# A change to a kernel

A Trainium2 kernel in raw Bass. Each change is traced through the code before it is run; then its result is given, and at the end why.

## The inputs

From the reference program:

~~~python
D_MODEL = 1024
BATCH = 1
SEQ = 512
DEPTH = 1
LRU_WIDTH = 1024
LRU_BLOCKS = 16
LRU_BLOCK_W = LRU_WIDTH // LRU_BLOCKS
CONV_WIDTH = 4
LRU_C = 8.0
HEAD_DIM = 64
N_Q_HEADS = 16
N_KV_HEADS = 4
Q_PER_KV = N_Q_HEADS // N_KV_HEADS
ATTN_WIDTH = N_Q_HEADS * HEAD_DIM
KV_WIDTH = N_KV_HEADS * HEAD_DIM
WINDOW = 128
BLOCK = 128
ROPE_THETA = 10000.0
D_FF = 2816
MACARON_SCALE = 0.5
NORM_EPS = 1e-6
MASK_VALUE = -1e30
IN_WIDTH = 2 * LRU_WIDTH + ATTN_WIDTH + 2 * KV_WIDTH + 2 * D_MODEL
IN_SPLITS = (
    LRU_WIDTH,
    2 * LRU_WIDTH,
    2 * LRU_WIDTH + ATTN_WIDTH,
    2 * LRU_WIDTH + ATTN_WIDTH + KV_WIDTH,
    2 * LRU_WIDTH + ATTN_WIDTH + 2 * KV_WIDTH,
    2 * LRU_WIDTH + ATTN_WIDTH + 2 * KV_WIDTH + D_MODEL,
)
DEPTH_2 = 2
GRID_W = 64
CTX_LEN = 256
N_EVEN = (DEPTH_2 + 1) // 2
N_ODD = DEPTH_2 // 2
EPS = 1e-6
FOURIER_GROUPS = 4
FOURIER_GROUP_DIM = 128
FOURIER_WIDTH = FOURIER_GROUPS * FOURIER_GROUP_DIM
CONV_GROUPS = 4
CONV_WIDTH_2 = 512
CONV_K = 3
def setup_inputs(seed=0):
    out = dict(first_inputs(seed))
    for name, value in second_inputs(seed + 1).items():
        if name != "x":
            out[name + "_2"] = value
    return out
def setup_inputs(seed=0):
    import zlib
    import numpy as np
    out = dict(_drawn_inputs(seed))
    spreads = {}
    factors = {'lru_b_a': 8.0,
     'lru_b_x': 8.0,
     'attn_sinks': 4.373,
     'ffn2_post_g': 2.977,
     'ctx_2': 4.66,
     'b_mod_2': 4.467,
     'norm_mix_g_2': 6.726,
     'norm_ffn_g_2': 35.295,
     'q_norm_g_2': 64.0,
     'k_norm_g_2': 64.0,
     'sink_logit_2': 8.0,
     'b_router_g_2': 64.0,
     'b_router_e_2': 64.0}
    for name, (base, spread) in spreads.items():
        noise = np.random.default_rng([zlib.crc32(name.encode()), seed]).standard_normal(out[name].shape)
        drawn = base * np.exp(spread * noise) if base else spread * noise
        out[name] = __import__('jax').numpy.asarray(drawn.astype(out[name].dtype))
    for name, factor in factors.items():
        out[name] = (out[name] * factor).astype(out[name].dtype)
    return out
~~~

## The kernel

This version passes the check below. Parts that the changes do not touch are left out, as marked.

~~~python
from contextlib import ExitStack
import numpy as np
import concourse.bass as bass
from concourse import mybir
F32 = mybir.dt.float32
F32R = mybir.dt.float32r
I32 = mybir.dt.int32
U32 = mybir.dt.uint32
ACT = mybir.ActivationFunctionType
ALU = mybir.AluOpType
AX = mybir.AxisListType
P = 128
D = 1024
KT = D // P
S = 512
C = 256
SC = S + C
FF = 2816
FT = FF // P
HD = 64
# ... lines 21 to 23 left out
NE = 32
NG = 4
EF = 512
MB = 64
NBMAX = -(-2 * SC // MB) + NE
TABW = NBMAX + 1
CONV1 = 4
LRU_C = 8.0
SLOT = FT * P
# ... lines 33 to 37 left out
ROUTE = NG + NE
TT = SC // P
LT = S // P
# ... lines 41 to 51 left out
def dense_plan():
    rounds, loads, plan, at = 1, 0, {}, {"w": 0, "d": 0}
    for name, chunks, n in DENSE:
        kind = "d" if name.startswith("down") else "w"
# ... lines 56 to 59 left out
VECS = [("ffn1_pre_g", 8), ("ffn1_post_g", 8), ("mix_pre_g", 8), ("mix_post_g", 8), ("ffn2_pre_g", 8),
        ("ffn2_post_g", 8), ("conv_w", 32), ("conv_b", 8), ("lru_b_a", 8), ("lru_b_x", 8), ("lru_lambda", 8),
        ("norm_mix", 16), ("norm_ffn", 16), ("conv_w2", 12), ("q_g", 1), ("k_g", 1), ("cond", 16), ("b_mod", 192),
# ... lines 63 to 69 stand in the diff
    for name, n in fields:
        out[name] = (at, n)
# ... lines 72 to 76 left out
def program(nc, d):
    ctx = ExitStack()
    with ctx:
        def sb(name, shape, dt=F32):
            return ctx.enter_context(nc.sbuf_tensor(name, shape, dt))
# ... lines 82 to 85 left out
        with ExitStack() as plain:
            def shared(name, n):
                return plain.enter_context(nc.sbuf_tensor(name, [P, n], F32))
            slot = [shared(f"slot{s}", SLOT) for s in range(2)]
# ... lines 90 to 112 left out
        tmp = sb("tmp", [P, 4, S])
        def vec(name):
            a, n = VEC_AT[name]
            return vecs[:, a:a + n]
        def const(name):
            a, n = CONST_AT[name]
            return consts[:, a:a + n]
        def part(at, shape):
            n = int(np.prod(shape))
            assert at + n <= BIG, (at, shape)
            v = big[:, at:at + n]
            names = "abcd"[:len(shape)]
            return v.rearrange(f"p ({' '.join(names)}) -> p {' '.join(names)}",
                               **{c: x for c, x in zip(names, shape)}) if len(shape) > 1 else v
        ident, ones = const("ident"), const("ones")
        u1 = ar_u[:, 0:KT * S].rearrange("p (k t) -> p k t", k=KT)
        u2 = ar_u[:, :].rearrange("p (k t) -> p k t", k=KT)
# ... lines 130 to 143 left out
        qt2 = part(0, [KT, S])
        kt2 = part(KT * S, [2, SC])
        v2 = part(KT * S + 2 * SC, [TT, C])
# ... lines 147 to 161 left out
        m0 = 6 * 2048
        xg = part(m0, [D])
        xT = part(m0 + D, [KT, MB])
        hsil = part(m0 + 2 * D, [EF])
        hmul = part(m0 + 2 * D + EF, [EF])
        hT = part(m0 + 3 * D, [EF // P, MB])
# ... lines 168 to 173 stand in the diff
        gsel = part(rt + 240, [TT, NG])
        ecand = part(rt + 264, [TT, NE])
        elog = part(rt + 456, [TT, NE])
        oh = [part(rt + 648 + 192 * n, [TT, NE]) for n in range(2)]
        both = part(rt + 1032, [TT, NE])
        rank = part(rt + 1224, [TT, NE])
        over = part(rt + 1416, [TT, NE])
        wr = part(rt + 1608, [KT, ROUTE])
        scal = part(rt + 1896, [12, TT])
        nbb = part(rt + 1968, [P])
# ... lines 184 to 191 stand in the diff
        exp_i = sb("exp_i", [1, TABW + 1], I32)
        bank = [ctx.enter_context(nc.psum_tensor(f"bank{i}", [P, 512], F32)) for i in range(8)]
        loaded = sem("loaded")
        lru_loaded, dft_loaded, wr_loaded = sem("lru_loaded"), sem("dft_loaded"), sem("wr_loaded")
        wload = [sem(f"wload{s}") for s in range(2)]
        full = [sem(f"full{j}") for j in range(4)]
        free = [sem(f"free{j}") for j in range(4)]
# ... lines 199 to 209 left out
        rope_full, rope_free, rope_ready = sem("rope_full"), sem("rope_free"), sem("rope_ready")
        qsq_ready, qsum_full, qstd_ready, qn_ready = (sem(n) for n in ("qsq_ready", "qsum_full", "qstd_ready", "qn_ready"))
        q_staged, s_full, s_evac, max_ready = (sem(n) for n in ("q_staged", "s_full", "s_evac", "max_ready"))
        exp_ready, t_full, t_evac = (sem(n) for n in ("exp_ready", "t_full", "t_evac"))
        o_full, y_norm, turn_full, o_evac = (sem(n) for n in ("o_full", "y_norm", "turn_full", "o_evac"))
# ... lines 215 to 223 stand in the diff
        mdone = [[sem(f"mdone{c}_{l}") for c in range(2)] for l in range(2)]
# ... lines 225 to 245 left out
        def att_schedule(eng, order, last):
# ... lines 247 to 254 left out
            for m in range(UNITS, UNITS + last):
# ... lines 256 to 261 stand in the diff
            return at + sum(att_groups(second, x % LT)[1] for x in range(m)) + per_round * i
# ... lines 263 to 265 left out
        def _(sp):
            for dst, src in ((consts[:, :], d["consts"]), (vecs[:, :], d["vecs"]), (lat[:, :, :], d["x"])):
                sp.dma_start(dst, src).then_inc(loaded, 16)
            def load_mod(n):
                sp.wait_ge(mod_full, n + 1)
                sp.dma_start(mslot, d["wm"][bass.ds(n, 1)].rearrange("a p n -> (a p) n")).then_inc(mod_load, 16)
            def stream(name, its, mod=None):
                r0, l0, c0 = plan[name]
                with sp.Fori(0, its) as i:
                    for s in range(2):
                        sp.wait_ge(full[2 * s + 1], r0 + i)
                        sp.dma_start(slot[s][:, 0:CHUNK],
                                     d["w"][bass.ds(c0 + 2 * i + s, 1)].rearrange("a p n -> (a p) n")).then_inc(wload[s], 16)
                        if mod is not None:
                            load_mod(2 * mod + s + 2 * i)
            def stream_down(name):
                r0, l0, c0 = plan[name]
# ... lines 283 to 360 left out
        def _(pe):
# ... lines 362 to 374 left out
                    mm = nc.tensor.matmul(bank[6][:, 2 * t:2 * t + 2], mrow[:, t * P:(t + 1) * P], const("quads"), start=True, stop=True)
# ... lines 376 to 459 left out
            def normed(n, k):
                if n:
                    pe.wait_ge(u_ready, KT * (n - 1) + k + 1)
# ... lines 463 to 473 left out
            def attend(second, u0, qs, sm, pT, yo, kt, v):
# ... lines 475 to 490 left out
                def spread(i, m, late=False):
# ... lines 492 to 494 left out
                    for g in range(2, groups) if late else range(min(groups, 2)):
                        at = groups_before(second, 0, m) + g
                        pe.wait_ge(t_evac, groups_before(second, i, m) + g + 1)
                        for x in range(4 * g, min(4 * g + 4, 2 * per)):
                            tr = nc.tensor.transpose(bank[4 + at % 2][:, (x % 4) * P:(x % 4 + 1) * P],
# ... lines 500 to 503 left out
                def values(i, m):
                    n, kv = m % LT, m // LT
                    lo, hi, _ = att_tiles(second, n)
                    per, groups = att_groups(second, n)
                    pe.wait_ge(t_evac, groups_before(second, i, m) + groups + 2)
                    pe.wait_ge(y_norm, u0 + m + 1 + 8 * i)
                    pe.wait_ge(o_evac, u0 + m + 1 + 8 * i)
                    for s in range(2):
                        for x in range(per):
                            tile = lo + x if x < hi - lo else LT + x - (hi - lo)
                            mm = nc.tensor.matmul(bank[6 + m % 2][:, s * HD:(s + 1) * HD],
                                                  pT[:, m % 2, (s * per + x) * P:(s * per + x + 1) * P],
                                                  v[:, tile, (2 * kv + s) * HD:(2 * kv + s + 1) * HD],
                                                  start=(x == 0), stop=(x == per - 1))
                    mm.then_inc(o_full, 1)
                def turn(i, m):
# ... lines 520 to 550 stand in the diff
                pe.wait_ge(q["nblk"], l + 1)
                nc.tensor.matmul(bank[5][:, 0:NE], nbb[0:NE, :], const("tri_lt")[0:NE, :], start=True, stop=True)
                nc.tensor.matmul(bank[6][0:NE, 0:2], const("tri_le")[0:NE, :], nbb[0:NE, 0:2], start=True, stop=True)
# ... lines 554 to 559 stand in the diff
                    nc.tensor.matmul(bank[2][:, 0:MB], xg[lo, 0:D:KT], ident[lo, lo], start=True, stop=True)
                    for k in range(1, KT):
                        tr = nc.tensor.transpose(bank[2][:, k * MB:(k + 1) * MB], xg[lo, k:D:KT], ident[lo, lo])
                    tr.then_inc(q["xt_full"], 1)
                def up(b, first=False):
                    pe.wait_ge(q["xt_ready"], b + 1)
                    if not first:
                        pe.wait_ge(q["h_ready"], b)
                    for c in range(2):
                        pe.wait_ge(mload[l][c], 16 * (b + 1))
                        pe.wait_ge(mload[l][2 + c], 16 * (b + 1))
                        for k in range(4):
                            flags = dict(start=(c == 0 and k == 0), stop=(c == 1 and k == 3))
                            ga = nc.tensor.matmul(bank[0][lo, :], xT[:, 4 * c + k, :], wslot[c][:, k * EF:(k + 1) * EF], **flags)
                            if k == 3:
                                ga.then_inc([mdone[l][0], q["gate_full"]][c], 1)
# ... lines 576 to 693 left out
            norm_sum(u2, context=True)
            moe_layer(0)
# ... lines 696 to 726 stand in the diff
            dense("wo", 2, lambda j, k: f[:, k, :])
            phase.end()
# ... lines 729 to 731 left out
        def _(act):
# ... lines 733 to 807 left out
            def attend(second, u0, qs, sm, pT, yo):
# ... lines 809 to 817 left out
                def copies(i, m):
                    per, groups = att_groups(second, m % LT)
                    for g in range(groups):
                        at = groups_before(second, 0, m) + g
                        w = min(4, 2 * per - 4 * g) * P
                        act.wait_ge(t_full, groups_before(second, i, m) + g + 1)
                        nc.scalar.activation(pT[:, m % 2, 4 * g * P:4 * g * P + w], bank[4 + at % 2][:, 0:w],
                                             ACT.Copy).then_inc(t_evac, 1)
                def outputs(i, m):
                    n, kv = m % LT, m // LT
                    act.wait_ge(turn_full, u0 + m + 3 + 8 * i)
                    nc.scalar.activation(f[:, bass.ds(4 * kv + i, 1), n * P:(n + 1) * P].rearrange("p a t -> p (a t)"),
                                         bank[6 + m % 2][:, P:2 * P], ACT.Copy).then_inc(o_evac, 1)
                att_schedule(act, [(2, copies), (4, outputs), (0, exps)], 4)
# ... lines 832 to 846 stand in the diff
                        act.wait_ge(q["h_ready"], b)
                    nc.scalar.activation(hsil[MB:2 * MB, :], bank[0][0:MB, :], ACT.Silu).then_inc(q["sg_ready"], 1)
                def copy_y(b, first=False):
# ... lines 850 to 852 left out
                    nc.scalar.activation(ysb, bank[4][:, :], ACT.Copy).then_inc(q["y_ready"], 1)
# ... lines 854 to 951 left out
            for g in range(4):
                if g > 0:
                    act.wait_ge(dft_full, g)
                for h in range(3):
                    act.wait_ge(ac_full, 3 * g + h + 1)
                    nc.scalar.activation(ac[:, 2 * h:2 * h + 2, :], bank[h][:, :], ACT.Copy).then_inc(ac_ready, 1)
                act.wait_ge(dft_full, g + 1)
                nc.scalar.activation(yt[:, g, 0:S], bank[3][:, :], ACT.Copy)
                nc.scalar.activation(yt[:, g, S:SC], bank[4][:, 0:C], ACT.Copy).then_inc(dft_evac, 1)
# ... lines 961 to 966 left out
            squares(cxt[:, :, :], u2, S, last=False)
# ... lines 968 to 989 stand in the diff
                nc.scalar.activation(tmp[:, 2 + x % 2, 0:n], bank[4][:, 0:n], ACT.Sqrt, bias=const("eps"),
                                     scale=1.0 / HD).then_inc(qstd_ready, 1)
# ... lines 992 to 999 left out
        def _(dve):
# ... lines 1001 to 1097 left out
            def rope(src, cos, sin, count0):
                for x, a in enumerate(src):
                    dve.wait_ge(rope_full, count0 + x + 1)
                    nc.vector.tensor_tensor(rs[:, 0:S], bank[6][:, :], sin, ALU.mult).then_inc(rope_free, 1)
                    nc.vector.tensor_tensor(a, a, cos, ALU.mult)
                    dve.drain()
                    nc.vector.tensor_tensor(a, a, rs[:, 0:S], ALU.add)
# ... lines 1105 to 1115 stand in the diff
                    nc.vector.tensor_reduce(dst, src, AX.X, op)
                    dve.drain()
# ... lines 1118 to 1124 left out
                    dve.drain()
                sc = lambda x: scal[:, x, 0:nt]
# ... lines 1127 to 1133 stand in the diff
                dve.drain().then_inc(q["gexp_in"], 1)
                dve.wait_ge(q["gexp"], l + 1)
# ... lines 1136 to 1171 left out
                nc.vector.tensor_scalar(cmpb[0:NE, 0:nthr], const("thr")[0:NE, 0:nthr], col[0:NE, 0:1], None, ALU.is_lt)
# ... lines 1173 to 1175 left out
                nc.vector.tensor_scalar(nbb[0:NE, :], ones[0:NE, :], col[0:NE, 1:2], None, ALU.mult)
                dve.drain().then_inc(q["nblk"], 1)
# ... lines 1178 to 1185 stand in the diff
                ovi = over[:, 0:nt, :].bitcast(I32)
                nc.vector.tensor_copy(ovi, rkv)
# ... lines 1188 to 1190 left out
                ovv = lg[:, 0:nt, 0:NE]
                nc.vector.tensor_copy(ovv, ovi)
                dve.drain()
# ... lines 1194 to 1215 stand in the diff
                def mul(b, first=False):
# ... lines 1217 to 1220 left out
                    nc.vector.tensor_tensor(hmul[MB:2 * MB, :], hsil[MB:2 * MB, :], bank[0][MB:2 * MB, :], ALU.mult).then_inc(q["h_ready"], 1)
                def copy_h(b):
                    dve.wait_ge(q["htp_full"], b + 1)
                    nc.vector.tensor_copy(hT, bank[6][:, 0:EF // P * MB]).then_inc(q["ht_ready"], 1)
# ... lines 1225 to 1358 left out
            def gated_add(name, l, its, context):
                r0 = plan[name][0]
                g1 = mod[:, l, 2, :, :].rearrange("p k c -> p (k c)")
                with dve.Fori(0, its) as i:
                    for j in range(4):
                        dve.wait_ge(full[j], r0 + 1 + i)
# ... lines 1365 to 1372 left out
                        nc.vector.scalar_tensor_tensor(xv, bank[j][:, 0:n], small[:, 64 + j:65 + j], xv, ALU.mult,
                                                       ALU.add).then_inc(free[j], 1)
            gated_add("even_out", 0, 4, True)
            phase.end()
# ... lines 1377 to 1392 stand in the diff
            gated_add("wo", 1, 2, False)
# ... lines 1394 to 1398 left out
        def _(pool):
            phase = Phase(pool)
            def attend(u0, qt, qs):
                with pool.Fori(0, ROUNDS) as i:
                    for m in range(UNITS):
                        n, kv = m % LT, m // LT
                        pool.wait_ge(s_full, u0 + m + 1 + 8 * i)
                        nc.gpsimd.tensor_copy(qs[:, kv, n * P:(n + 1) * P],
                                              qt[:, bass.ds(4 * kv + i, 1), n * P:(n + 1) * P].rearrange("p a t -> p (a t)")
# ... lines 1408 to 1430 stand in the diff
                        pool.wait_ge(q["xt_full"], b)
                    nc.gpsimd.tensor_copy(idx_u[:, :], tab_u[:, bass.ds(b, 1)])
                    pool.drain()
                    pool.indirect_dma_start(out=xg[0:MB, :], out_offset=None, in_=d["rows"][l],
                                            in_offset=bass.IndirectOffsetOnAxis(ap=idx_u[:, :], axis=0)).then_inc(q["gathered"], 16)
# ... lines 1436 to 1443 left out
                for t in range(nt):
                    if t > 0:
# ... lines 1446 to 1452 stand in the diff
                w0 = (n - 1) * FFN_PIECES
                def low(s, at, ring, count):
                    pool.wait_ge(wh_ready, count)
# ... lines 1456 to 1460 left out
                for k in range(KT):
                    pool.wait_ge(uh_ready, KT * (n - 1) + k + 1)
                    nc.gpsimd.tensor_tensor(u_low[:, k, :], tmp[:, k % 2, :], u_high[:, k, :].bitcast(F32), ALU.subtract).then_inc(u_ready, 1)
# ... lines 1464 to 1472 left out
                for T in range(KT):
                    for p in range(DOWN_PIECES):
                        if T > 0 or p > 1:
                            at, ring = down_piece(T, p)
# ... lines 1477 to 1501 left out
    return tiles(np.stack([w.reshape(D, n, P) for w in ws], 2).reshape(D, -1))
# ... lines 1503 to 1509 left out
    return np.ascontiguousarray(np.concatenate([named[n].reshape(P, w) for n, w in spec], 1))
# ... lines 1511 to 1513 left out
def constants():
# ... lines 1515 to 1528 left out
    axis = (p % HD) // half
# ... lines 1530 to 1533 left out
    out["gdesc"] = np.tile(np.arange(NG, 0, -1), (P, 1))
# ... lines 1535 to 1541 stand in the diff
    def pair(n):
        ang = 2 * np.pi * ((np.arange(n)[:, None] * np.arange(n)[None, :]) % n) / n
        return np.cos(ang) / np.sqrt(n), np.sin(ang) / np.sqrt(n)
    def rows(m):
# ... lines 1546 to 1549 left out
def kernel(**inputs):
# ... lines 1551 to 1577 left out
    named |= {"norm_mix": columns(x["norm_mix_g_2"]), "norm_ffn": columns(x["norm_ffn_g_2"]), "conv_w2": columns(x["conv_w_2"][0]),
              "q_g": np.tile(x["q_norm_g_2"][0], 2)[:, None], "k_g": np.tile(x["k_norm_g_2"][0], 2)[:, None],
# ... lines 1580 to 1589 left out
    nc = bacc.Bacc("TRN2", target_bir_lowering=False, num_devices=1)
    d = {n[3:]: nc.dram_tensor(n, v.shape, F32, kind="ExternalInput").ap() for n, v in arrays.items()}
# ... lines 1592 to 1598 stand in the diff
    return np.ascontiguousarray(out.transpose(2, 1, 0).reshape(1, S, D))
~~~

## The check

Each version is built for the chip and then run in the instruction-level simulator with its race detector on. The run must end, and the outputs must be finite and agree with the reference within bounds. A version can fail by a data race, a semaphore race, a deadlock, NaN or inf, wrong values, a read of memory that it has not written, or a refusal by the build. The simulator fills memory that was never written with NaN and refuses most reads of bytes that still belong to an earlier tile.

## Change 1, to the kernel above

~~~diff
--- before.py
+++ after.py
@@ -63,7 +63,7 @@
         ("sinks1", 16), ("sinks2", 16), ("route_b", 2 * TT * ROUTE)]
 CONSTS = [("ident", 128), ("ones", 128), ("swap1", 128), ("swap2", 128), ("headsum", 128), ("before", 128),
           ("mask1", 256), ("mask2", 384), ("cos1", S), ("sin1", S), ("cos2", S), ("sin2", S),
-          ("eps", 1), ("quads", 2), ("gdesc", NG), ("edesc", NE), ("tri_lt", NE), ("tri_le", NE), ("blocks", TABW), ("thr", 16)]
+          ("eps", 1), ("quads", 2), ("gdesc", NG), ("edesc", NE), ("tri_lt", NE), ("tri_le", NE), ("count", max(TABW, MB)), ("tok", TT), ("thr", 16)]
 DFT = [("cs_d", 2 * P), ("c_ctx", 2 * C), ("s_ctx", 2 * C), ("c_lat", 4 * S), ("s_lat", 4 * S)]
 def offsets(fields):
     at, out = 0, {}
@@ -168,6 +168,7 @@
         ysb = part(m0 + 3 * D + EF, [EF])
         yget = [part(m0 + 4 * D + EF + n * D, [D]) for n in range(2)]
         fsum = part(m0 + 6 * D + EF, [D])
+        row_bufs = [xg] + yget
         rt = m0 + 7 * D + EF
         lg = part(rt, [TT, ROUTE])
         ge = part(rt + 216, [TT, NG])
@@ -184,8 +185,10 @@
         cmpb = part(rt + 2096, [TABW + 1])
         col = part(rt + 2096 + TABW + 1, [8])
         pos_f = part(rt + 2200, [2, 2, TT])
-        pos_u = sb("pos_u", [P, 2, 2, TT], U32)
-        tok_u = sb("tok_u", [P, TT], U32)
+        place = part(rt + 2200 + 4 * TT, [2, TT])
+        at_place = part(m0 + 2 * D, [2 * TT, MB])
+        in_block = part(m0 + 2 * D + 2 * TT * MB, [2 * TT, TABW])
+        pos_u = sb("pos_u", [P, 2, TT], U32)
         tab_u = sb("tab_u", [MB, TABW], U32)
         zeros = sb("zeros", [P, ZERO])
         idx_u = sb("idx_u", [MB, 1], U32)
@@ -215,9 +218,9 @@
         ac_full, ac_ready, dft_full, dft_evac, conv_ready = (sem(n) for n in ("ac_full", "ac_ready", "dft_full", "dft_evac", "conv_ready"))
         mrg_ready = sem("mrg_ready")
         routing = {n: sem(n) for n in ("logits", "gexp_in", "gexp", "eexp_in", "eexp", "onehot", "counts", "nblk", "starts", "cmp",
-                                       "exp_row", "expert", "pos")}
+                                       "exp_row", "expert", "ranks", "tab_in", "tab_full", "table")}
         moe = [routing | {n: sem(f"{n}_{l}") for n in
-                          ("xt_tr", "xt_cp", "xt_out", "zeros", "scatter", "table", "gathered", "xt_full", "xt_ready", "gate_full",
+                          ("xt_tr", "xt_cp", "xt_out", "gathered", "xt_full", "xt_ready", "gate_full",
                            "up_full", "sg_ready", "h_ready", "htp_full", "ht_ready", "y_full", "y_ready", "y_written", "y_last", "got",
                            "sum_ready", "sum_tr", "sum_read", "w2_done")} for l in range(2)]
         mload = [[sem(f"mload{c}_{l}") for c in range(6)] for l in range(2)]
@@ -256,6 +259,9 @@
                 for delay, step in order:
                     if m - delay < UNITS:
                         step(*unit_at(ROUNDS - 1, m - delay))
+        HEAD_TILES = [qt2[:, x, :] for x in range(KT)] + [kt2[:, x, a:b] for x in range(2) for a, b in ((0, S), (S, SC))]
+        ROTATED = list(range(KT + 1)) + [KT + 2]
+        ROPE_LAG = 2
         def groups_before(second, i, m):
             per_round = 2 * sum(att_groups(second, n)[1] for n in range(LT))
             at = 2 * ROUNDS * LT if second else 0
@@ -520,31 +526,16 @@
                     pe.wait_ge(y_norm, u0 + m + 3 + 8 * i)
                     nc.tensor.transpose(bank[6 + m % 2][:, P:2 * P], yo[:, m % 2, :], ident).then_inc(turn_full, 1)
                 att_schedule(pe, [(2, spread), (0, scores), (2, spread_late), (3, values), (4, turn)], 4)
-            def rope(at, src, swap, count0):
-                for x, a in enumerate(src):
-                    pe.wait_ge(rope_free, count0 + x + 1)
-                    at(x)
-                    nc.tensor.matmul(bank[6][:, 0:a.shape[1]], swap, a, start=True, stop=True).then_inc(rope_full, 1)
             def moe_layer(l):
                 q, nt = moe[l], TILES_OF[l]
-                normed(8 + 2 * l, KT - 1)
-                for t in range(nt):
-                    if t > 0:
-                        pe.wait_ge(q["xt_cp"], 2 * t)
-                    for k in range(KT):
-                        tr = nc.tensor.transpose(bank[k // 4][:, (k % 4) * P:(k % 4 + 1) * P], u2[:, k, t * P:(t + 1) * P], ident)
-                    tr.then_inc(q["xt_tr"], 1)
                 pe.wait_ge(wr_loaded, 16 * (l + 1))
-                for t in range(nt):
-                    for k in range(KT):
-                        mm = nc.tensor.matmul(bank[2][:, t * ROUTE:(t + 1) * ROUTE], u2[:, k, t * P:(t + 1) * P], wr[:, k, :],
+                for k in range(KT):
+                    normed(8 + 2 * l, k)
+                    for t in range(nt):
+                        mm = nc.tensor.matmul(bank[2 + t][:, 0:ROUTE], u2[:, k, t * P:(t + 1) * P], wr[:, k, :],
                                               start=(k == 0), stop=(k == KT - 1))
                 mm.then_inc(q["logits"], 1)
                 pe.wait_ge(q["onehot"], l + 1)
-                for t in range(nt):
-                    for j in range(t + 1):
-                        nc.tensor.matmul(bank[3][:, t * NE:(t + 1) * NE], ones if j < t else const("before"), both[:, j, :],
-                                         start=(j == 0), stop=(j == t))
                 for j in range(nt):
                     mm = nc.tensor.matmul(bank[4][0:NE, 0:2], both[:, j, :], ones[:, 0:2], start=(j == 0), stop=(j == nt - 1))
                 mm.then_inc(q["counts"], 1)
@@ -554,6 +545,23 @@
                 nc.tensor.matmul(bank[7][0:2, TABW:TABW + 2], nbb[0:NE, 0:2], ones[0:NE, 0:2], start=True, stop=True).then_inc(q["starts"], 1)
                 pe.wait_ge(q["cmp"], l + 1)
                 nc.tensor.matmul(bank[6][0:2, 64:64 + TABW], ones[0:NE, 0:2], cmpb[0:NE, 0:TABW], start=True, stop=True).then_inc(q["exp_row"], 1)
+                for t in range(nt):
+                    for j in range(t + 1):
+                        mm = nc.tensor.matmul(bank[3][:, t * NE:(t + 1) * NE], ones if j < t else const("before"), both[:, j, :],
+                                         start=(j == 0), stop=(j == t))
+                mm.then_inc(q["ranks"], 1)
+                for t in range(nt):
+                    if t > 0:
+                        pe.wait_ge(q["xt_cp"], t)
+                    for k in range(KT):
+                        tr = nc.tensor.transpose(bank[k // 4][:, (k % 4) * P:(k % 4 + 1) * P], u2[:, k, t * P:(t + 1) * P], ident)
+                    tr.then_inc(q["xt_tr"], 1)
+                    if t == 2:
+                        pe.wait_ge(q["tab_in"], l + 1)
+                        for x in range(2 * nt):
+                            mm = nc.tensor.matmul(bank[2][0:MB, 0:TABW], at_place[:, x, :], in_block[:, x, :],
+                                                  start=(x == 0), stop=(x == 2 * nt - 1))
+                        mm.then_inc(q["tab_full"], 1)
                 lo, hi = slice(0, MB), slice(MB, 2 * MB)
                 def spread_x(b):
                     pe.wait_ge(q["gathered"], 16 * (b + 1))
@@ -696,31 +704,34 @@
             norm_sum(u2, context=True)
             dense("q2", 2, lambda j, k: u2[:, k, 0:S], norm=9)
             r0, l0, _ = plan["kv2"]
-            pe.wait_ge(wload[0], 16 * (l0 + 1))
-            for j in range(4):
-                pe.wait_ge(free[j], r0)
+            def keys(j):
                 a, n = ((0, S), (S, C))[j % 2]
                 for k in range(KT):
                     mm = nc.tensor.matmul(bank[j][:, 0:n], slot[0][:, (j // 2) * KT * P + k * P:(j // 2) * KT * P + (k + 1) * P],
                                           u2[:, k, a:a + n], start=(k == 0), stop=(k == KT - 1))
                 mm.then_inc(full[j], 1)
-            pe.wait_ge(wload[1], 16 * (l0 + 1))
-            for j in range(4):
-                pe.wait_ge(free[j], r0 + 1)
-                for t in ((0, 1), (2, 3), (4,), (5,))[j]:
+            def values(j):
+                for at, t in enumerate(((0, 1), (2, 3), (4,), (5,))[j]):
                     for k in range(KT):
-                        mm = nc.tensor.matmul(bank[j][:, (t % 2 if j < 2 else 0) * C:(t % 2 if j < 2 else 0) * C + C],
-                                              u2[:, k, t * P:(t + 1) * P], slot[1][:, k * C:(k + 1) * C],
+                        mm = nc.tensor.matmul(bank[j][:, at * C:(at + 1) * C], u2[:, k, t * P:(t + 1) * P], slot[1][:, k * C:(k + 1) * C],
                                               start=(k == 0), stop=(k == KT - 1))
                 mm.then_inc(full[j], 1)
-            for x in range(KT + 4):
-                pe.wait_ge(qsq_ready, x + 1)
-                if x > 0:
-                    pe.wait_ge(qstd_ready, x)
-                n = C if x in (KT + 1, KT + 3) else S
-                nc.tensor.matmul(bank[4][:, 0:n], const("headsum"), tmp[:, x % 2, 0:n], start=True, stop=True).then_inc(qsum_full, 1)
-            rope(lambda x: pe.wait_ge(qn_ready, x + 1 if x <= KT else KT + 3), [qt2[:, x, :] for x in range(KT)] + [kt2[:, x, 0:S] for x in range(2)],
-                 const("swap2"), 10)
+            for x in range(len(HEAD_TILES) + ROPE_LAG):
+                if x < 8:
+                    if x % 4 == 0:
+                        pe.wait_ge(wload[x // 4], 16 * (l0 + 1))
+                    pe.wait_ge(free[x % 4], r0 + x // 4)
+                    (keys, values)[x // 4](x % 4)
+                if x < len(HEAD_TILES):
+                    pe.wait_ge(qsq_ready, x + 1)
+                    if x > 0:
+                        pe.wait_ge(qstd_ready, x)
+                    n = HEAD_TILES[x].shape[1]
+                    nc.tensor.matmul(bank[4][:, 0:n], const("headsum"), tmp[:, x % 2, 0:n], start=True, stop=True).then_inc(qsum_full, 1)
+                if x - ROPE_LAG in ROTATED:
+                    pe.wait_ge(qn_ready, x - ROPE_LAG + 1)
+                    pe.wait_ge(rope_free, 10 + ROTATED.index(x - ROPE_LAG) + 1)
+                    nc.tensor.matmul(bank[6][:, :], const("swap2"), HEAD_TILES[x - ROPE_LAG], start=True, stop=True).then_inc(rope_full, 1)
             phase.end()
             attend(True, 32, *att_views(att2, 5 * P), kt2, v2)
             phase.end()
@@ -832,15 +843,19 @@
             def moe_layer(l):
                 q, nt = moe[l], TILES_OF[l]
                 act.dma_start(wr, d["wr"][l]).then_inc(wr_loaded, 16)
-                for t in range(nt):
-                    act.wait_ge(q["xt_tr"], t + 1)
-                    if t > 0:
-                        act.wait_ge(q["xt_out"], 16 * t)
-                    nc.scalar.activation(xg[:, 0:512], bank[0][:, :], ACT.Copy).then_inc(q["xt_cp"], 1)
                 act.wait_ge(q["gexp_in"], l + 1)
                 nc.scalar.activation(ge[:, 0:nt, :], ge[:, 0:nt, :], ACT.Exp).then_inc(q["gexp"], 1)
                 act.wait_ge(q["eexp_in"], l + 1)
                 nc.scalar.activation(scal[:, 5, 0:nt], scal[:, 4, 0:nt], ACT.Exp).then_inc(q["eexp"], 1)
+                for t in range(nt):
+                    row = row_bufs[t % len(row_bufs)]
+                    act.wait_ge(q["xt_tr"], t + 1)
+                    if t > 0 and t % len(row_bufs) == 0:
+                        act.wait_ge(q["xt_out"], 16 * t)
+                    nc.scalar.activation(row[:, 0:512], bank[0][:, :], ACT.Copy)
+                    nc.scalar.activation(row[:, 512:D], bank[1][:, :], ACT.Copy).then_inc(q["xt_cp"], 1)
+                    act.wait_ge(q["xt_cp"], t + 1)
+                    act.dma_start(d["rows"][l][t * P:(t + 1) * P, :], row).then_inc(q["xt_out"], 16)
                 def silu(b, first=False):
                     act.wait_ge(q["gate_full"], b + 1)
                     if not first:
@@ -968,22 +983,29 @@
             squares(lat[:, :, :], u2)
             std(context=True)
             evacuate("q2", 2, lambda x: qt2[:, bass.ds(x, 1), :].rearrange("p a t -> p (a t)"))
+            act.drain()
             r0 = plan["kv2"][0]
-            for j in range(4):
-                act.wait_ge(full[j], r0 + 1)
-                a, n = ((0, S), (S, C))[j % 2]
-                nc.scalar.activation(kt2[:, j // 2, a:a + n], bank[j][:, 0:n], ACT.Copy).then_inc(free[j], 1)
-            for j in range(4):
-                act.wait_ge(full[j], r0 + 2)
-                a, n = ((0, 2), (2, 2), (4, 1), (5, 1))[j]
-                nc.scalar.activation(v2[:, a:a + n, :], bank[j][:, 0:n * C], ACT.Copy).then_inc(free[j], 1)
-            act.drain()
-            heads = [qt2[:, x, :] for x in range(KT)] + [kt2[:, x, a:b] for x in range(2) for a, b in ((0, S), (S, SC))]
-            for x, a in enumerate(heads):
-                n = a.shape[1]
+            def head_squares(x):
                 if x > 1:
                     act.wait_ge(qsum_full, x - 1)
-                nc.scalar.activation(tmp[:, x % 2, 0:n], a, ACT.Square).then_inc(qsq_ready, 1)
+                if x == KT:
+                    act.drain()
+                nc.scalar.activation(tmp[:, x % 2, 0:HEAD_TILES[x].shape[1]], HEAD_TILES[x], ACT.Square).then_inc(qsq_ready, 1)
+            head_squares(0)
+            for x in range(len(HEAD_TILES)):
+                if x < 8:
+                    j = x % 4
+                    act.wait_ge(full[j], r0 + 1 + x // 4)
+                    if x < 4:
+                        a, n = ((0, S), (S, C))[j % 2]
+                        dst = kt2[:, j // 2, a:a + n]
+                    else:
+                        a, t = ((0, 2), (2, 2), (4, 1), (5, 1))[j]
+                        dst, n = v2[:, a:a + t, :], t * C
+                    nc.scalar.activation(dst, bank[j][:, 0:n], ACT.Copy).then_inc(free[j], 1)
+                if x + 1 < len(HEAD_TILES):
+                    head_squares(x + 1)
+                n = HEAD_TILES[x].shape[1]
                 act.wait_ge(qsum_full, x + 1)
                 if x > 1:
                     act.wait_ge(qn_ready, x - 1)
@@ -1105,11 +1127,6 @@
                     dve.drain()
             def moe_layer(l):
                 q, nt = moe[l], TILES_OF[l]
-                for t in range(nt):
-                    dve.wait_ge(q["xt_tr"], t + 1)
-                    if t > 0:
-                        dve.wait_ge(q["xt_out"], 16 * t)
-                    nc.vector.tensor_copy(xg[:, 512:D], bank[1][:, :]).then_inc(q["xt_cp"], 1)
                 def bc(x, n):
                     return x.unsqueeze(2).to_broadcast([P, x.shape[1], n])
                 def over_last(dst, src, op):
@@ -1127,7 +1144,8 @@
                 lgv, gev, gsv, elv, ecv = lg[:, 0:nt, :], ge[:, 0:nt, :], gsel[:, 0:nt, :], elog[:, 0:nt, :], ecand[:, 0:nt, :]
                 dve.wait_ge(q["logits"], l + 1)
                 rb = vec("route_b")[:, l * TT * ROUTE:l * TT * ROUTE + nt * ROUTE]
-                nc.vector.tensor_tensor(lgv.rearrange("p t r -> p (t r)"), bank[2][:, 0:nt * ROUTE], rb, ALU.add)
+                for t in range(nt):
+                    nc.vector.tensor_tensor(lgv[:, t, :], bank[2 + t][:, 0:ROUTE], rb[:, t * ROUTE:(t + 1) * ROUTE], ALU.add)
                 dve.drain()
                 over_last(sc(0), lgv[:, :, 0:NG], ALU.max)
                 nc.vector.tensor_tensor(gev, lgv[:, :, 0:NG], bc(sc(0), NG), ALU.subtract)
@@ -1178,8 +1196,13 @@
                 dve.wait_ge(q["starts"], l + 1)
                 nc.vector.tensor_copy(col[0:NE, 2:3], bank[6][0:NE, 0:1])
                 dve.drain()
-                nc.vector.tensor_scalar(cmpb[0:NE, 0:TABW], const("blocks")[0:NE, :], col[0:NE, 2:3], None, ALU.is_ge)
+                nc.vector.tensor_scalar(cmpb[0:NE, 0:TABW], const("count")[0:NE, 0:TABW], col[0:NE, 2:3], None, ALU.is_ge)
                 dve.drain().then_inc(q["cmp"], 1)
+                dve.wait_ge(q["exp_row"], l + 1)
+                nc.vector.tensor_scalar(exp_i[0:1, 0:TABW], bank[6][0:1, 64:64 + TABW], float(NE - 1), None, ALU.min)
+                nc.vector.tensor_scalar(exp_i[0:1, TABW:TABW + 1], bank[7][0:1, TABW:TABW + 1], -1.0, None, ALU.add)
+                dve.drain().then_inc(q["expert"], 1)
+                dve.wait_ge(q["ranks"], l + 1)
                 rkv = rank[:, 0:nt, :]
                 nc.vector.tensor_copy(rkv.rearrange("p t e -> p (t e)"), bank[3][:, 0:nt * NE])
                 dve.drain()
@@ -1194,22 +1217,28 @@
                 nc.vector.tensor_copy(nbb[:, 0:NE], bank[5][:, 0:NE])
                 dve.drain()
                 start = nbb[:, 0:NE].unsqueeze(1).to_broadcast([P, nt, NE])
-                nc.vector.scalar_tensor_tensor(ecv, rkv, float(TABW), start, ALU.mult, ALU.add)
+                nc.vector.tensor_tensor(ecv, ovv, start, ALU.add)
                 nc.vector.scalar_tensor_tensor(elv, start, float(MB), rkv, ALU.mult, ALU.add)
-                dve.drain()
-                nc.vector.scalar_tensor_tensor(ecv, ovv, 1.0 - MB * TABW, ecv, ALU.mult, ALU.add)
                 dve.drain()
                 for which, src in ((0, elv), (1, ecv)):
                     for x in range(2):
                         nc.vector.tensor_tensor(lg[:, 0:nt, 0:NE], oh[x][:, 0:nt, :], src, ALU.mult)
                         dve.drain()
                         over_last(pos_f[:, which, x, 0:nt], lg[:, 0:nt, 0:NE], ALU.add)
-                        nc.vector.tensor_copy(pos_u[:, which, x, 0:nt], pos_f[:, which, x, 0:nt])
-                dve.drain().then_inc(q["pos"], 1)
-                dve.wait_ge(q["exp_row"], l + 1)
-                nc.vector.tensor_scalar(exp_i[0:1, 0:TABW], bank[6][0:1, 64:64 + TABW], float(NE - 1), None, ALU.min)
-                nc.vector.tensor_scalar(exp_i[0:1, TABW:TABW + 1], bank[7][0:1, TABW:TABW + 1], -1.0, None, ALU.add)
-                dve.drain().then_inc(q["expert"], 1)
+                dve.drain()
+                blk, row = pos_f[:, 1, :, 0:nt], pos_f[:, 0, :, 0:nt]
+                nc.vector.tensor_copy(pos_u[:, :, 0:nt], row)
+                nc.vector.scalar_tensor_tensor(place[:, :, 0:nt], blk, -float(MB), row, ALU.mult, ALU.add)
+                dve.drain()
+                for t in range(nt):
+                    for x in range(2):
+                        nc.vector.tensor_scalar(at_place[:, 2 * t + x, :], const("count")[:, 0:MB], place[:, x, t:t + 1], None, ALU.is_equal)
+                        nc.vector.tensor_scalar(in_block[:, 2 * t + x, :], const("count")[:, 0:TABW], pos_f[:, 1, x, t:t + 1],
+                                                const("tok")[:, t:t + 1], ALU.is_equal, ALU.mult)
+                dve.drain().then_inc(q["tab_in"], 1)
+                dve.wait_ge(q["tab_full"], l + 1)
+                nc.vector.tensor_copy(tab_u[:, :], bank[2][0:MB, 0:TABW])
+                dve.drain().then_inc(q["table"], 1)
                 def copy_x(b):
                     dve.wait_ge(q["xt_full"], b + 1)
                     nc.vector.tensor_copy(xT, bank[2][:, :]).then_inc(q["xt_ready"], 1)
@@ -1377,16 +1406,17 @@
             mod_norm(0, 1, True)
             moe_layer(0)
             mod_norm(1, 0, True)
-            heads = [qt2[:, x, :] for x in range(KT)] + [kt2[:, x, a:b] for x in range(2) for a, b in ((0, S), (S, SC))]
-            for x, a in enumerate(heads):
-                n = a.shape[1]
-                dve.wait_ge(qstd_ready, x + 1)
-                nc.vector.reciprocal(tmp[:, 2 + x % 2, 0:n], tmp[:, 2 + x % 2, 0:n])
-                dve.drain()
-                nc.vector.scalar_tensor_tensor(a, a, vec("q_g") if x < KT else vec("k_g"), tmp[:, 2 + x % 2, 0:n], ALU.mult,
-                                               ALU.mult).then_inc(qn_ready, 1)
-            dve.drain()
-            rope([qt2[:, x, :] for x in range(KT)] + [kt2[:, x, 0:S] for x in range(2)], const("cos2"), const("sin2"), 10)
+            for x in range(len(HEAD_TILES) + ROPE_LAG):
+                if x < len(HEAD_TILES):
+                    a, n = HEAD_TILES[x], HEAD_TILES[x].shape[1]
+                    dve.wait_ge(qstd_ready, x + 1)
+                    nc.vector.reciprocal(tmp[:, 2 + x % 2, 0:n], tmp[:, 2 + x % 2, 0:n])
+                    dve.drain()
+                    nc.vector.scalar_tensor_tensor(a, a, vec("q_g") if x < KT else vec("k_g"), tmp[:, 2 + x % 2, 0:n], ALU.mult,
+                                                   ALU.mult).then_inc(qn_ready, 1)
+                    dve.drain()
+                if x - ROPE_LAG in ROTATED:
+                    rope([HEAD_TILES[x - ROPE_LAG]], const("cos2"), const("sin2"), 10 + ROTATED.index(x - ROPE_LAG))
             phase.end()
             attend(True, 32, *att_views(att2, 5 * P), vec("sinks2"), const("mask2"))
             phase.end()
@@ -1408,23 +1438,7 @@
                                               ).then_inc(q_staged, 1)
             def moe_layer(l):
                 q, nt = moe[l], TILES_OF[l]
-                table = d["table"][l]
-                nc.gpsimd.memset(tab_u[:, :], 0)
-                nc.gpsimd.iota(tok_u[:, :], pattern=[[P, TT]], base=0, channel_multiplier=1)
-                pool.drain()
-                pool.dma_start(table.rearrange("(p n) o -> p (n o)", n=TABW), tab_u[:, :]).then_inc(q["zeros"], 16)
-                for t in range(nt):
-                    pool.wait_ge(q["xt_cp"], 2 * (t + 1))
-                    pool.dma_start(d["rows"][l][t * P:(t + 1) * P, :], xg).then_inc(q["xt_out"], 16)
-                pool.wait_ge(q["zeros"], 16)
-                pool.wait_ge(q["pos"], l + 1)
-                for t in range(nt):
-                    for x in range(2):
-                        pool.indirect_dma_start(out=table, out_offset=bass.IndirectOffsetOnAxis(ap=pos_u[:, 1, x, t:t + 1], axis=0),
-                                                in_=tok_u[:, t:t + 1], in_offset=None).then_inc(q["scatter"], 16)
-                pool.wait_ge(q["scatter"], 32 * nt)
-                pool.dma_start(tab_u[:, :], table.rearrange("(p n) o -> p (n o)", n=TABW)).then_inc(q["table"], 16)
-                pool.wait_ge(q["table"], 16)
+                pool.wait_ge(q["table"], l + 1)
                 pool.wait_ge(q["xt_out"], 16 * nt)
                 def gather(b, first=False):
                     if not first:
@@ -1446,7 +1460,7 @@
                         pool.wait_ge(q["sum_ready"], t)
                     for x in range(2):
                         pool.indirect_dma_start(out=yget[x], out_offset=None, in_=d["yb"][l],
-                                                in_offset=bass.IndirectOffsetOnAxis(ap=pos_u[:, 0, x, t:t + 1], axis=0)
+                                                in_offset=bass.IndirectOffsetOnAxis(ap=pos_u[:, x, t:t + 1], axis=0)
                                                 ).then_inc(q["got"], 16)
                 phase.end()
             def ffn(n):
@@ -1535,7 +1549,8 @@
     out["edesc"] = np.tile(np.arange(NE, 0, -1), (P, 1))
     e = np.arange(NE)
     out["tri_lt"], out["tri_le"] = np.tile(e[:, None] < e, (P // NE, 1)), np.tile(e[:, None] <= e, (P // NE, 1))
-    out["blocks"] = np.tile(np.arange(TABW), (P, 1))
+    out["count"] = np.tile(np.arange(max(TABW, MB)), (P, 1))
+    out["tok"] = p[:, None] + P * np.arange(TT)
     out["thr"] = np.tile(MB * np.arange(16), (P, 1))
     return fields({k: np.asarray(v, np.float32) for k, v in out.items()}, CONSTS)
 def fourier():
@@ -1592,7 +1607,6 @@
     d["out"] = nc.dram_tensor("out", (P, KT, S), F32, kind="ExternalOutput").ap()
     d["rows"] = [nc.dram_tensor(f"rows{l}", (t, D), F32, kind="Internal").ap() for l, t in enumerate((SC, S))]
     d["yb"] = [nc.dram_tensor(f"yb{l}", (NBMAX * MB, D), F32, kind="Internal").ap() for l in range(2)]
-    d["table"] = [nc.dram_tensor(f"table{l}", (MB * TABW, 1), U32, kind="Internal").ap() for l in range(2)]
     program(nc, d)
     r = run_bass_kernel_spmd(nc, [arrays], core_ids=[0])
     out = np.asarray(r.results[0]["out"])
~~~

### Trace

1. Hunks in order.
- `blocks` becomes `count` (width 64) plus `tok`.
- `row_bufs = [xg, yget[0], yget[1]]`.
- New `place`, `at_place`, `in_block`; `pos_u` becomes [P,2,TT].
- Semaphores `ranks`, `tab_in`, `tab_full`, `table` are shared over layers; `pos`, `zeros`, `scatter` go.
- `HEAD_TILES`, `ROTATED`, `ROPE_LAG`.
- PE MoE: logits go k-outer into `bank[2+t]`; ranks (bank 3) and row transposes (banks 0, 1) move after `exp_row`; a table matmul writes bank 2.
- PE layer 2: keys, values, headsum (bank 4) and rope (bank 6) interleave.
- ACT copies both row halves and issues the `rows` DMA on `xt_out`; ACT and DVE layer 2 interleave.
- DVE builds the one-hot operands and `tab_u`.
- Pool loses the memset, iota, zeros DMA, row DMAs and scatter; host constants change.

2. Layout. NBMAX = 1536/64 + 32 = 56, TABW = 57. `at_place` spans m0+2048..m0+2816 and `in_block` m0+2816..m0+3500. `xg` ends at m0+1024 and `yget` spans m0+4608..m0+6656, so the row buffers are disjoint from both. The new views alias `hsil`, `hmul` and `hT`, whose writers follow `gathered`, which follows `table`, which follows `tab_full`. `place` takes rt+2224..2236, directly after the 24 words of `pos_f`; `part` asserts against `BIG`, whose value is left out. PE rope removal: no remaining printed PE line calls `rope`; the left-out lines cannot be checked.

3. Logits. Layer 0, nt = 6: banks 2..7, one accumulation group per bank, columns 0:36. The Trainium skill, "PSUM — Partial Sum Buffer", says a first matmul clears the written bits over the bank that holds its output, so the six interleaved groups do not disturb each other. DVE reads after `logits`, which rides on the last matmul; the same page says matmuls complete in program order. The later writes to banks 3..7 follow `onehot`, which DVE raises after those reads. Are earlier readers of banks 2..7 ordered before k = 0? PE waits only `normed(8+2l, k)`, that is `u_ready`. The norm lines are left out, so this stays open.

4. Routing order on DVE. Bank 6 columns 64:121 are read after `exp_row`, bank 3 after `ranks`, bank 5 after `starts`. During these reads PE writes bank 3 (before `ranks`) and banks 0, 1 only. The last write to banks 6 and 7 is the `exp_row` matmul. No bank is shared between two engines at once here.

5. Table values. `ecv` = `ovv` + `start` is the block number, `elv` = 64·start + rank is the row, and `place` = row − 64·block. The old index was 57·rank + start + ovv·(1 − 64·57) = 57·place + block, which is the same cell [place, block]. The matmul sums `at_place[p, m] · in_block[p, b]` over p and the 12 slices; each cell holds one token id below 768, or zero, as the memset gave. Writers before the first read: DVE writes slices 0..2nt−1, drains, raises `tab_in`. PE waits `tab_in >= l+1` at t = 2, reached for nt = 6 and nt = 4. Output [64, 57] fp32 fits one bank. Whether the build accepts the odd free size 57 or the pointer pair `pos_f`, `tok` (both fp32): a 57-wide matmul already stands at `exp_row`, and equal dtypes meet the pointer rule. DVE reads bank 2 after `tab_full`; `spread_x` rewrites it after `gathered`, behind `table`. Pool reads `tab_u` and `pos_u` after `table >= l+1`, a drained DVE increment.

6. Row transposes. PE at t waits `xt_cp >= t`; ACT raises `xt_cp` once per tile on its second copy. Both banks are therefore read before PE rewrites them. The last wait before `tab_in` is for `ranks`, issued before the loop, so t = 2 forms no cycle.

7. Row buffers against the DMAs, layer 0:
- t = 0, 1, 2: ACT writes `xg`, `yget[0]`, `yget[1]` and issues DMA0, DMA1, DMA2, each after `xt_cp >= t+1`.
- t = 3: `wait_ge(xt_out, 48)`. Only three DMAs are issued, so 48 means all three landed. `xg` is rewritten and DMA3 issued.
- t = 4: 4 % 3 = 1, no wait; `yget[0]` was read by DMA1, covered by the wait at 48.
- t = 5: `yget[1]`, DMA2, covered likewise.
Pool waits 96, the full total, before the gather into `xg`. For layer 1, with its own semaphore, the waits are 48 and 64. Several DMAs share `xt_out`, and the Trainium skill, "DMA: Bandwidth & Descriptors", warns that partial counts on a shared semaphore mislead. Could DMA3's increments meet the wait at 48? DMA3 is issued by ACT after that wait passes. Could Pool's 96 pass early? It needs every increment. Both waits are whole totals.

8. Layer 2 interleave, cycle test. PE trip x: kv matmuls (x < 8), headsum x (needs `qsq_ready >= x+1`, `qstd_ready >= x`), rope x−2. ACT trip x: copy (needs `full`), square x+1 (needs `qsum_full >= x`), sqrt x (needs `qsum_full >= x+1`, `qn_ready >= x−1`). Trip 0: ACT square 0, PE keys(0), headsum 0, ACT copy, square 1, sqrt 0. Trip 4: values(0) waits `free[0] >= r0+1`, raised by the ACT copy at trip 0. DVE trip x: norm x, then rope x−2, which needs PE trip x's rope matmul. That matmul needs headsum x (done, since sqrt x was awaited), `qn_ready >= x−1`, and `rope_free` from DVE trip x−1. PE trip x+1 needs sqrt x, which needs only norm x−2. Trips 12, 13: tile 10 rotates at x = 12 with index 9 (`rope_free >= 20`, `rope_full >= 20`); tile 11 is not rotated. No cycle.

9. Layer 2 data. Square x+1 writes `tmp[:, (x+1)%2]` after `qsum_full >= x`, so headsum x−1 has read it. Headsum x rewrites bank 4 after `qstd_ready >= x`. Sqrt x rewrites `tmp[2 + x%2]` after `qn_ready >= x−1`. `qt2` squares follow `act.drain()`; `kt2` copies at trips 0..3 precede the drain at `x == KT`. DVE norm x overwrites tile x after sqrt x, which follows headsum x and square x. The rope multiply overwrites the tile after `rope_full`, so PE has read it. `rs` is written by rope after `rope_full`; the drain after the add separates trips. Does ACT's write of `kt2`/`v2` meet a rotation? Tiles 8 and 10 rotate at trips 10 and 12, well behind their squares. keys(0) rewrites `slot`-fed bank 0 after `free[0] >= r0`. `HEAD_TILES` order: 8 and 10 are the 0:S parts, matching `ROTATED`. Bank 6 width 512 matches.

10. Removed waits. Pool's `xt_cp`, `zeros`, `pos`, `scatter` waits guarded removed work; `pos` is replaced by `table`. The SP queue's use of `expert` lies in left-out lines and it now fires earlier, still after `exp_i` is drained.

11. Weighing. No printed line yields a certain fault. Possible ones: logits into banks 3..7 at k = 0 against left-out norm readers, and the row buffer reuse. The riskiest printed access is the rewrite of `yget[0]` and `yget[1]` at t = 4, 5, closed by `act.wait_ge(q["xt_out"], 16 * t)` at t = 3. The forecast is a pass.

Verdict before the run: it passes the check (chance of passing: 62 in 100).

### Result

The version passed the check.

## Why change 1 passed

A near version failed with a semaphore race:

~~~text
SemaphoreRace: Activation (I-5775) waits for semaphore $183 xt_out_0 >= 16, which can be met by Activation (I-5762) (incremented it to 16) and also by Activation (I-5772) (incremented it to 48): on hardware the wait may pass after either.
~~~

From that version to this one (the hunks that bear on the fault; 14 others are left out):

~~~diff
--- before.py
+++ after.py
@@ -842,6 +851,6 @@
                     row = row_bufs[t % len(row_bufs)]
                     act.wait_ge(q["xt_tr"], t + 1)
-                    if t >= len(row_bufs):
-                        act.wait_ge(q["xt_out"], 16 * (t - len(row_bufs) + 1))
+                    if t > 0 and t % len(row_bufs) == 0:
+                        act.wait_ge(q["xt_out"], 16 * t)
                     nc.scalar.activation(row[:, 0:512], bank[0][:, :], ACT.Copy)
                     nc.scalar.activation(row[:, 512:D], bank[1][:, :], ACT.Copy).then_inc(q["xt_cp"], 1)
~~~

The weakest place was the reuse of `row_bufs` on ScalarE, where all `rows` DMAs of a layer increment one semaphore, `xt_out`. The line `if t > 0 and t % len(row_bufs) == 0: act.wait_ge(q["xt_out"], 16 * t)` keeps it right. At t = 3 it waits for 48, the total of the three DMAs issued so far, and the fourth is issued only after that wait. All three buffers have then been read, so t = 4 and t = 5 need no wait.

The near version waited for `16 * (t - len(row_bufs) + 1)`, which is 16 at t = 3, with three DMAs possibly in flight. The message names this wait, `xt_out_0 >= 16`. I-5775 is likely the t = 3 wait of layer 0; I-5762 and I-5772 are likely the DMAs of t = 0 and t = 2.

The rule comes from the message and from the Trainium skill, "DMA: Bandwidth & Descriptors": each DMA engine posts its own increment, so a later DMA's completions can fill a partial count on a shared semaphore. On a chip ScalarE could then overwrite `xg` while its DMA still reads it (not run). The simulator pass settles nothing about the chip.

The trace in hindsight. The forecast was right. Step 7 decided it: 48 at t = 3 is the total of the DMAs issued, as are Pool's 96 and 64. Step 4 is false in "The last write to banks 6 and 7 is the `exp_row` matmul": that matmul writes bank 6, and the write to bank 7 carries `starts`. Step 8's "needs only norm x−2" is false: sqrt x also waits `qsum_full >= x+1`. Step 8's "`rope_free` from DVE trip x−1" is false at x = 12: tile 9 is not in `ROTATED`, so DVE trip 11 raises no `rope_free`, and the rotation before it is that of tile 8 at trip 10. Step 3's "PE waits only `normed(8+2l, k)`" is false: PE also waits `wr_loaded >= 16 * (l + 1)` before the logits. None of these errors touches the outcome. Steps 2, 3 and 10 rested on left-out lines (`BIG`, the norm readers, the `onehot` increment, the use of `expert`), and step 5 on the unseen forming of `ovv`. The pass settles these for the simulator.

To carry over. When a ring of buffers is emptied by DMAs that share one semaphore, check that each wait value equals 16 times the number of DMAs issued before that wait, or that the increments of each DMA it leaves out are ordered after those it counts. A wait sized for the oldest DMA alone can be met by later ones that are ordered neither after it nor after the wait.
